# A change to a kernel

A Trainium2 kernel in raw Bass. Each change is traced through the code before it is run; then its result is given, and at the end why.

## The inputs

From the reference program:

~~~python
D_MODEL = 1024
BATCH = 1
SEQ = 512
DEPTH = 4
N_MIXERS = 3
EPS = 1e-6
N_POOL_LAYERS = (DEPTH + 2) // 3
N_GDN_LAYERS = (DEPTH + 1) // 3
N_MLA_LAYERS = DEPTH // 3
POOL_WIDTH = 2 * D_MODEL
POOL_WINDOWS = (2, 4, 8, 16)
POOL_GROUP = POOL_WIDTH // len(POOL_WINDOWS)
GDN_HEADS = 8
GDN_DK = 128
GDN_DV = 256
GDN_CONV = 4
GDN_CHUNK = 64
GDN_QK = GDN_HEADS * GDN_DK
GDN_V = GDN_HEADS * GDN_DV
GDN_CONV_CH = 2 * GDN_QK + GDN_V
GDN_IN = 2 * GDN_QK + 2 * GDN_V + 2 * GDN_HEADS
MLA_HEADS = 16
MLA_NOPE = 128
MLA_ROPE = 64
MLA_V = 128
MLA_Q_LORA = 768
MLA_KV_LORA = 512
MLA_QK = MLA_NOPE + MLA_ROPE
MLA_WIDTH = MLA_HEADS * MLA_V
MLA_IN = MLA_Q_LORA + MLA_KV_LORA + MLA_ROPE + MLA_WIDTH
ROPE_THETA = 10000.0
Q_BLOCK = 128
DEPTH_2 = 2
CHUNK = 64
QBLOCK = 128
MAX_STREAM_OFFSET = 4096
D_SSD = D_MODEL
SSD_HEADDIM = 64
SSD_HEADS = D_SSD // SSD_HEADDIM
SSD_GROUPS = 4
D_STATE = 128
SSD_CONV = 4
SSD_CHUNK = CHUNK
D_CONV = D_MODEL
CONF_KERNEL = 31
DIFF_HEADS = 8
def setup_inputs(seed=0):
    out = dict(first_inputs(seed))
    for name, value in second_inputs(seed + 1).items():
        if name != "x":
            out[name + "_2"] = value
    return out
def setup_inputs(seed=0):
    import zlib
    import numpy as np
    out = dict(_drawn_inputs(seed))
    spreads = {}
    factors = {'pool_scale': 3.197,
     'gdn_norm_g': 4.18,
     'mla_q_norm_g': 8.0,
     'mla_kv_norm_g': 8.0,
     'a_conv_b_2': 2.768,
     'a_d_skip_2': 2.899,
     'a_dw_b_2': 5.383,
     'a_ln_w_2': 4.267,
     'a_ln_b_2': 8.0,
     'c_q_norm_w_2': 5.064,
     'c_k_norm_w_2': 4.475,
     'c_lq1_2': 4.045,
     'c_lk1_2': 7.879,
     'c_lk2_2': 8.0,
     'c_subln_w_2': 3.91}
    for name, (base, spread) in spreads.items():
        noise = np.random.default_rng([zlib.crc32(name.encode()), seed]).standard_normal(out[name].shape)
        drawn = base * np.exp(spread * noise) if base else spread * noise
        out[name] = __import__('jax').numpy.asarray(drawn.astype(out[name].dtype))
    for name, factor in factors.items():
        out[name] = (out[name] * factor).astype(out[name].dtype)
    return out
~~~

## The kernel

This version passes the check below. Parts that the changes do not touch are left out, as marked.

~~~python
import math
from contextlib import ExitStack
import numpy as np
SEQ, D = 512, 1024
P = 128
KD = D // P
EPS = 1e-6
RING = 4
BANKS = 4
SLOT = 1024
DMA_SCRATCH = 1024
LO_PIECE = 256
# ... lines 13 to 25 left out
class Stream:
    def __init__(self, sections):
        self.sec = {}
        slots, banks, tiles, first, next_bank = [0] * RING, [0] * BANKS, 0, 0, 0
# ... lines 30 to 60 left out
    def uses(self, sec, i, j):
        s = self.sec[sec]
        pos, before = s["slot"][j]
# ... lines 64 to 66 left out
    def bank_uses(self, sec, i, j, m):
        s = self.sec[sec]
        b, before, _ = s["tile"][j][m]
# ... lines 70 to 72 left out
        _, _, through = s["tile"][j][m]
# ... lines 74 to 78 left out
        self.at_start, self.after = [], {x: [] for x in flat}
# ... lines 80 to 94 left out
class Steps:
    def __init__(self, sem, counts):
        self.sem, self.counts, self.n = sem, counts, 0
    def turn(self):
        self.n = 0
    def done(self, name):
        self.n += 1
# ... lines 102 to 107 stand in the diff
def program(nc, T, out, counts, layers):
    from concourse import mybir
# ... lines 110 to 126 left out
    with top:
# ... lines 128 to 130 left out
        def sem(name):
            return top.enter_context(nc.semaphore(name))
        def steps(section, *engines):
            return [Steps(sem(f"{section}_{e}"), counts.setdefault((section, e), {})) for e in engines]
        xT = sb("xT", [P, KD, SEQ])
        xh = sb("xh", [P, KD, SEQ], F32R)
        xl = sb("xl", [P, KD, SEQ], F32R)
# ... lines 138 to 140 left out
        R = sb("R", [P, SEQ])
        Rt = sb("Rt", [P, SEQ])
        sq = sb("sq", [P, 2, SEQ])
        cst = sb("cst", [P, 2 * P])
        ident = cst[:, 0:P]
        ones = cst[:, P:2 * P]
        bias = sb("bias", [P, len(BIASES)])
        par = sb("par", [P, PARAMS["end"][1]])
        psum = top.enter_context(nc.psum_tensor("psum", [P, 8, SEQ], F32))
        def gbank(b):
            return psum[:, b, :]
        def wbank(b):
            return psum[:, BANKS + b, :]
        raw_landed = [sem(f"raw_landed{q}") for q in range(RING)]
        hi_ready = [sem(f"hi_ready{q}") for q in range(RING)]
        lo_ready = [sem(f"lo_ready{q}") for q in range(RING)]
        slot_used = [sem(f"slot_used{q}") for q in range(RING)]
        tile_ready = sem("tile_ready")
        bank_taken = [sem(f"bank_taken{b}") for b in range(BANKS)]
        consts_in = sem("consts_in")
        out_stored = sem("out_stored")
# ... lines 162 to 192 left out
        def slot_hi(act, sec, i, j):
# ... lines 194 to 197 left out
            act.activation(whi[:, q, 0:nk * nm * P], raw[:, q, 0:nk * nm * P], ACT.Copy).then_inc(hi_ready[q], 1)
# ... lines 199 to 210 left out
        def product(pe, sec, i, j, m, hi, lo, waits=None, k0=0, k1=None, between=None):
            q = W.pos(sec, j)
            nk, nm = W.sec[sec]["items"][j]
            b = W.bank(sec, j, m)
            k1 = nk if k1 is None else k1
            if m == k0 == 0:
                pe.wait_ge(lo_ready[q], W.uses(sec, i, j) + 2)
            if k0 == 0:
                pe.wait_ge(bank_taken[b], W.bank_uses(sec, i, j, m) + 1)
            for k in range(k0, k1):
                if waits and waits[k]:
                    pe.wait_ge(*waits[k])
                c = (k * nm + m) * P
                pe.matmul(gbank(b), whi[:, q, c:c + P], hi[:, k, :], start=k == 0, stop=False)
                pe.matmul(gbank(b), whi[:, q, c:c + P], lo[:, k, :], start=False, stop=False)
                done = pe.matmul(gbank(b), wlo[:, q, c:c + P], hi[:, k, :], start=False, stop=k == nk - 1)
                if k == nk - 1:
                    done.then_inc(*((slot_used[q], 1) if m == nm - 1 else (tile_ready, 1)))
                if between:
                    between(k)
# ... lines 231 to 235 left out
        def tile_taken(sec, i, j, m):
            return bank_taken[W.bank(sec, j, m)], W.bank_uses(sec, i, j, m) + 2
# ... lines 238 to 241 left out
        def loop(eng, n, body, first=False):
            if first:
                body(0, False)
            if n > 1:
                with eng.Fori(int(first), n - 1) as i:
                    body(i, False)
            body(n - 1, True)
        def param(name):
# ... lines 250 to 255 stand in the diff
            x_landed = [sem(f"x_landed{b}") for b in range(BLOCKS)]
            te, ve = steps("load_x", "tensor", "vector")
# ... lines 258 to 260 left out
                    sp.dma_start(xin[:, :, c], T["x"][0].rearrange("(t p) d -> p t d", p=P)[:, :, c])\
                      .then_inc(x_landed[b], 16)
            def tensor(pe):
                for k in range(KD):
                    pe.wait_ge(x_landed[k * BLOCKS // KD], 16)
                    if k >= BANKS:
                        pe.wait_ge(*ve.at(f"x {k - BANKS}"))
                    for t in range(NCH):
                        last = pe.transpose(wbank(k % BANKS)[:, t * P:(t + 1) * P],
                                            xin[:, t, k * P:(k + 1) * P], ident)
                    last.then_inc(*te.done(f"x {k}"))
            def vector(dve):
# ... lines 273 to 317 stand in the diff
                    if k >= 2:
                        act.wait_ge(*te.at(f"sum {k - 2}"))
                    if k == KD:
                        act.wait_ge(*te.at(f"sum {KD - 1}"))
                        act.activation(Rt[:, :], wbank(0), ACT.Ln, bias=bias[:, 0:1], scale=1.0 / D)\
                           .then_inc(*ae.done("ln 1"))
                        act.wait_ge(*ae.at("ln 1"))
                        act.activation(R[:, :], Rt[:, :], ACT.Exp, scale=-0.5).then_inc(*ae.done("R 1"))
                    if k >= KD:
                        act.wait_ge(*ve.at(f"x {k - KD}"))
                    act.activation(sq[:, k % 2, :], xT[:, k % KD, :], ACT.Square).then_inc(*ae.done(f"square {k}"))
                act.wait_ge(*te.at(f"sum {2 * KD - 1}"))
                act.activation(Rt[:, :], wbank(0), ACT.Ln, bias=bias[:, 0:1], scale=1.0 / D)\
                   .then_inc(*ae.done("ln 2"))
                act.wait_ge(*ae.at("ln 2"))
                act.activation(Rt[:, :], Rt[:, :], ACT.Exp, scale=-0.5).then_inc(*ae.done("R 2"))
            def sum_squares(pe, k):
                pe.wait_ge(*ae.at(f"square {k}"))
                pe.matmul(wbank(0), ones, sq[:, k % 2, :], start=k % KD == 0, stop=k % KD == KD - 1)\
                  .then_inc(*te.done(f"sum {k}"))
            def first_product(pe, sec, i, j):
                product(pe, sec, i, j, 0, xh, xl, [ve.at(f"lo {k}") for k in range(KD)],
                        between=lambda k: sum_squares(pe, k))
            def vector(dve):
                dve.wait_ge(*before)
                dve.tensor_tensor(gains[:, :], gain1, gain2, ALU.mult).then_inc(*ve.done("gains"))
                dve.wait_ge(*ve.at("gains"))
                for k in range(KD):
                    dve.tensor_scalar(xh[:, k, :], xT[:, k, :], gains[:, k:k + 1], None, ALU.mult)\
                       .then_inc(*ve.done(f"hi {k}"))
                    dve.wait_ge(*ve.at(f"hi {k}"))
                    dve.scalar_tensor_tensor(out=xl[:, k, :], in0=xT[:, k, :], scalar=gains[:, k:k + 1],
                                             in1=xh[:, k, :].bitcast(F32), op0=ALU.mult, op1=ALU.subtract)\
                       .then_inc(*ve.done(f"lo {k}"))
                dve.wait_ge(*ae.at("R 1"))
                dve.wait_ge(*ve.at(f"lo {KD - 1}"))
# ... lines 354 to 356 left out
                dve.wait_ge(*ae.at("R 2"))
                dve.wait_ge(*ve.at(f"x {KD - 1}"))
                dve.tensor_tensor(R[:, :], R[:, :], Rt[:, :], ALU.mult).then_inc(*ve.done("R"))
                dve.wait_ge(*ve.at("R"))
# ... lines 361 to 363 left out
        def add_to_x(dve, sec, i, j, tiles):
            for m, t in enumerate(tiles):
                add_tile(dve, sec, i, j, m, t)
        def add_tile(dve, sec, i, j, m, t):
            dve.wait_ge(*tile_done(sec, i, j, m))
            dve.tensor_tensor(xT[:, t, :], tile(sec, j, m), xT[:, t, :], ALU.add).then_inc(*taken(sec, j, m))
        def merge(*parts):
            out = {"steps": {}}
            for e in ("sync", "gpsimd", "scalar", "vector", "tensor"):
                fs = [p[e] for p in parts if e in p]
                if fs:
                    out[e] = (lambda fs: lambda eng: [f(eng) for f in fs] and None)(fs)
                ss = [s for p in parts for s in p.get("steps", {}).get(e, [])]
                if ss:
                    out["steps"][e] = ss
            return out
        def pool_layer(n, l):
            nv = norm(n, param(f"norm_g{(0, 3)[l]}"))
# ... lines 382 to 393 left out
            scale = param(f"pool_scale{l}")
            tables_in = sem(f"pool_tables_in{n}")
            ae, ve = steps(f"pool{n}", "scalar", "vector")
            def out_at(g, m):
                return (secs[g + 1], 0, (10 if g < 3 else 0) + m // 2, m % 2)
            def tables(act):
                act.wait_ge(*x_ready_before)
# ... lines 401 to 407 left out
            def scalar(act):
                for g in range(4):
# ... lines 410 to 412 left out
                    for m in range(G):
                        act.wait_ge(*tile_taken(secs[g], 0, 4 + m, 0))
                        act.activation(gate[:, m, :], gate[:, m, :], ACT.Silu).then_inc(*ae.done(f"silu {m}"))
# ... lines 416 to 421 stand in the diff
                    for m in range(KD):
                        product(pe, *out_at(g, m), yh[:, g % 2], yl[:, g % 2],
                                [ve.at(f"y lo {k}", g) for k in range(G)])
                for g in range(4):
                    for j in range(8):
                        if g == j == 0:
                            nv["first product"](pe, secs[0], 0, 0)
# ... lines 429 to 435 left out
            def vector(dve):
# ... lines 437 to 440 left out
                def take_u(g, m):
                    dve.wait_ge(*tile_done(secs[g], 0, m, 0))
                    if g:
                        dve.wait_ge(*ve.at(f"y lo {m}", g - 1))
                    dve.tensor_tensor(u[:, m, :], tile(secs[g], m, 0), R[:, :], ALU.mult).then_inc(*taken(secs[g], m, 0))
# ... lines 446 to 449 left out
                def pooled(g, pair):
                    w = WINDOWS[g]
                    for m in pair:
                        dve.wait_ge(*tile_taken(secs[g], 0, m, 0))
                        dve.tensor_tensor_scan(cum[:, m % 2, PAD:], onesrow[:, :], u[:, m, :], 0.0,
                                               ALU.mult, ALU.add).then_inc(*ve.done(f"cum {m}"))
                    for m in pair:
                        dve.wait_ge(*ve.at(f"cum {m}", g))
                        dve.tensor_tensor(d[:, m % 2, :], cum[:, m % 2, PAD:], cum[:, m % 2, PAD - w:PAD - w + SEQ],
                                          ALU.subtract).then_inc(*ve.done(f"window {m}"))
# ... lines 460 to 463 left out
                    for m in pair:
                        dve.wait_ge(*ve.at(f"head {m}", g))
                        dve.scalar_tensor_tensor(out=u[:, m, :], in0=d[:, m % 2, :], scalar=1.0 / w, in1=u[:, m, :],
                                                 op0=ALU.mult, op1=ALU.subtract).then_inc(*ve.done(f"p {m}"))
                    for m in pair:
                        dve.wait_ge(*ve.at(f"p {m}", g))
                        dve.tensor_copy(ph[:, m, :], u[:, m, :]).then_inc(*ve.done(f"p hi {m}"))
                    for m in pair:
                        dve.wait_ge(*ve.at(f"p hi {m}", g))
                        dve.tensor_tensor(pl[:, m, :], u[:, m, :], ph[:, m, :].bitcast(F32), ALU.subtract)\
                           .then_inc(*ve.done(f"p lo {m}"))
                def gated(g, m):
# ... lines 476 to 478 left out
                    dve.scalar_tensor_tensor(out=u[:, m, :], in0=tile(at[0], at[2], at[3]),
                                             scalar=scale[:, g * G + m:g * G + m + 1], in1=gate[:, m, :],
                                             op0=ALU.mult, op1=ALU.mult).then_inc(*taken(at[0], at[2], at[3]))
                    dve.wait_ge(*tile_taken(*at))
                    dve.tensor_copy(yh[:, g % 2, m, :], u[:, m, :]).then_inc(*ve.done(f"y hi {m}"))
                    dve.wait_ge(*ve.at(f"y hi {m}", g))
                    dve.tensor_tensor(yl[:, g % 2, m, :], u[:, m, :], yh[:, g % 2, m, :].bitcast(F32), ALU.subtract)\
                       .then_inc(*ve.done(f"y lo {m}"))
# ... lines 487 to 492 stand in the diff
                        take_u(g, m)
# ... lines 494 to 499 left out
                        gated(g, m)
# ... lines 501 to 515 stand in the diff
                    for h in range(2):
                        b = (2 * t + h) % BANKS
                        if 2 * t + h >= BANKS:
                            pe.wait_ge(*ve.at(f"y {t - 2} {h}"))
                        for k in range(4):
                            last = pe.transpose(wbank(b)[:, k * P:(k + 1) * P],
                                                xT[:, 4 * h + k, t * P:(t + 1) * P], ident)
# ... lines 523 to 539 left out
        def even_layer(n, l):
            nv = two_norms(n, param("final_g"), param("a_norm_w"))
            sections = [f"ev_{s}{n}" for s in ("dt", "first", "glu", "ssd", "last", "out")]
            dt_sec, first_sec, glu_sec, sec, last_sec, out_sec = sections
# ... lines 544 to 577 left out
            dtb, alog = param("a_dt_bias"), param("a_a_log")
            conv, dw = param("a_conv"), param("a_dw")
            dskip, snw = param("a_d_skip"), param("a_ssd_norm_w")
            lnw, lnb = param("a_ln_w"), param("a_ln_b")
            mask_in = sem("even_mask_in")
            ab, tb, vbs = steps(f"ev_dt{n}", "scalar", "tensor", "vector")
            ag, vg = steps(f"ev_glu{n}", "scalar", "vector")
            ap_, vp = steps(f"ev_prep{n}", "scalar", "vector")
# ... lines 586 to 592 stand in the diff
                return ap.rearrange("p (c n) -> p c n", c=NCH)
            def at(ap, i, per, k=0, w=1):
                return ap[:, ds(i * per + k, w)] if not isinstance(i, int) else ap[:, i * per + k:i * per + k + w]
            def dt_take(dve):
                dve.wait_ge(*tile_done(dt_sec, 0, 0, 0))
                dve.tensor_tensor(tmp[0], tile(dt_sec, 0, 0), R[:, :], ALU.mult).then_inc(*taken(dt_sec, 0, 0))
                dve.memset(Q[:, :], 0.0).then_inc(*vbs.done("Q zero"))
                dve.memset(ue[:, 0:PADU], 0.0).then_inc(*vbs.done("pad of ue"))
                dve.memset(uk[:, :, 0:PADU], 0.0).then_inc(*vbs.done("pads of uk"))
                dve.wait_ge(*vbs.at("pads of uk"))
            def dt_vector(dve):
                q = tmp[0][h16]
                dve.wait_ge(*tile_taken(dt_sec, 0, 0, 0))
# ... lines 606 to 616 left out
                dve.wait_ge(*ab.at("ln u"))
                dve.wait_ge(*vbs.at("1/den"))
                dve.tensor_tensor(tmp[3][h16], tmp[3][h16], tmp[4][h16], ALU.mult).then_inc(*vbs.done("ln/den"))
                dve.wait_ge(*vbs.at("ln/den"))
# ... lines 621 to 630 left out
                dve.memset(tmp[5], 1.0).then_inc(*vbs.done("ones"))
                dve.wait_ge(*vbs.at("ones"))
# ... lines 633 to 636 left out
                for c in range(NCH):
                    s = slice(c * P, (c + 1) * P)
                    dve.wait_ge(*vbs.at(f"cumsum {c}"))
                    dve.tensor_scalar(tmp[4][cs16, s], Q[cs16, s], Q[cs16, c * P + P - 1:(c + 1) * P], None,
                                      ALU.subtract).then_inc(*vbs.done(f"cs-last {c}"))
                dve.tensor_copy(small_[h16, 64:68], Q[cs16, P - 1::P]).then_inc(*vbs.done("last"))
# ... lines 643 to 1056 left out
            def vector(dve):
# ... lines 1058 to 1077 left out
                def out_turn(i, last):
# ... lines 1079 to 1082 left out
                    else:
                        out_vector(dve, 2 * i + 2, 0, lambda m: add_tile(dve, out_sec, i, 2 + m // 4, m % 4, m))
                loop(dve, 2, out_turn)
            def tables(act):
                act.wait_ge(*x_ready_before)
                act.dma_start(mU[:, :], T["gdn_masks"][:, 0:P]).then_inc(mask_in, 16)
            def sync(sp):
                for s in sections:
                    load_slots(s)(sp)
# ... lines 1092 to 1104 stand in the diff
            pre = sb("pre", [P, 4, 3 + SEQ])
            gp = sb("gp", [P, 2, SEQ])
# ... lines 1107 to 1137 left out
            ng = param("gdn_norm_g")
            dtb, alog = param("gdn_dt_bias"), param("gdn_a_log")
# ... lines 1140 to 1142 left out
                [masks[:, 3 + s, :] for s in range(3)]
            masks_in = sem("gdn_masks_in")
# ... lines 1145 to 1151 stand in the diff
                return ap.unsqueeze(1).to_broadcast([P, NCH, P])
            def each(q, i, width=P):
# ... lines 1154 to 1158 left out
            def gate_vector(dve):
                dve.wait_ge(*tile_done(gate_sec, 0, 0, 0))
                dve.tensor_tensor(tmp[0], tile(gate_sec, 0, 0), R[:, :], ALU.mult).then_inc(*taken(gate_sec, 0, 0))
                dve.memset(onesrow[:, :], 1.0).then_inc(*vbs.done("ones"))
                dve.memset(Q[:, :], 0.0).then_inc(*vbs.done("Q zero"))
                dve.wait_ge(*tile_taken(gate_sec, 0, 0, 0))
# ... lines 1165 to 1179 left out
                dve.wait_ge(*ab.at("ln u"))
                dve.wait_ge(*vbs.at("1/den"))
                dve.tensor_tensor(tmp[3][a8], tmp[3][a8], tmp[4][a8], ALU.mult).then_inc(*vbs.done("ln/den"))
                dve.wait_ge(*vbs.at("ln/den"))
# ... lines 1184 to 1422 left out
            def work_vector(dve, i, evac, fill):
# ... lines 1424 to 1508 left out
                for d in range(2):
                    dve.wait_ge(*ae.at(f"o square {d}", i))
# ... lines 1511 to 1519 left out
                for d in range(2):
                    dve.wait_ge(*ve.at(f"y {d}", i))
                    dve.tensor_copy(yh[:, d, :], yf[:, d, :]).then_inc(*ve.done(f"y hi {d}"))
                for d in range(2):
                    dve.wait_ge(*ve.at(f"y hi {d}", i))
                    dve.tensor_tensor(yl[:, d, :], yf[:, d, :], yh[:, d, :].bitcast(F32), ALU.subtract)\
                       .then_inc(*ve.done(f"y lo {d}"))
            def pieces(pe, s, i):
                for t in range(6):
                    for k in range(KD):
                        product(pe, s, i, t, 0, xh, xl, None, k, k + 1)
                        yield
# ... lines 1532 to 1537 stand in the diff
                    dve.wait_ge(*tile_done(s, i, *at))
                    dve.tensor_tensor(xT[:, m, :], tile(s, *at), xT[:, m, :], ALU.add).then_inc(*taken(s, *at))
                return add
            def tensor(pe):
                nv["first product"](pe, gate_sec, 0, 0)
                rest = pieces(pe, first_sec, 0)
                for _ in range((BANKS - 1) * KD):
# ... lines 1545 to 1559 left out
            def scalar(act):
# ... lines 1561 to 1572 left out
                    for j in (6, 7):
                        hi_after(act, sec, i, j, last)
# ... lines 1575 to 1580 stand in the diff
                for t in range(4):
                    evacuate(dve, first_sec, 0, t, 0)
# ... lines 1583 to 1587 left out
                def turn(i, last):
# ... lines 1589 to 1597 left out
                    normalize(dve, i + 1)
                    for m in range(4, 8):
# ... lines 1600 to 1607 stand in the diff
            def sync(sp):
                for s in (gate_sec, first_sec, sec, last_sec):
                    load_slots(s)(sp)
# ... lines 1611 to 1620 stand in the diff
                dve.tensor_copy(a, pos_i).then_inc(*st.done("pos"))
                dve.wait_ge(*st.at("pos"))
# ... lines 1623 to 1633 left out
            else:
# ... lines 1635 to 1638 left out
                act.activation(cosT, m, ACT.Sin, scale=-1.0, bias=bias[:, 2:3]).then_inc(*sa.done("cos"))
        def mla_layer(n, l):
            nv = norm(n, param("norm_g2"))
            c_sec, first_sec, sec, last_sec = f"mla_c{n}", f"mla_first{n}", f"mla{n}", f"mla_last{n}"
            PAIRS, CQ, CKV = 8, 6, 4
# ... lines 1644 to 1674 left out
            xr, xt = sq[:, 0, :], sq[:, 1, :]
            pos_in = sem("mla_pos_in")
            gq, gkv = param("mla_q_norm_g"), param("mla_kv_norm_g")
# ... lines 1678 to 1684 stand in the diff
            def c_slot(t):
                return t if t < CKV else t + 1
            def c_vector(dve):
# ... lines 1688 to 1690 left out
                rotary_tables(dve, None, vbs, ab, "vector", pos_i, cosT[:, :], sinT[:, :], tmp, param("mla_inv"),
# ... lines 1692 to 1696 left out
                def operand(t):
                    q = t >= CKV
                    hi, lo = (qh[:, t - CKV, :], ql[:, t - CKV, :]) if q else (kh[:, t, :], kl[:, t, :])
# ... lines 1700 to 1703 left out
                    dve.tensor_copy(hi, c[:, t, :]).then_inc(*vbs.done(f"c hi {t}"))
                    dve.wait_ge(*vbs.at(f"c hi {t}"))
                    dve.tensor_tensor(lo, c[:, t, :], hi.bitcast(F32), ALU.subtract).then_inc(*vbs.done(f"c lo {t}"))
# ... lines 1707 to 1709 left out
                dve.tensor_tensor(krx, tile(c_sec, CKV, 0), R[:, :], ALU.mult).then_inc(*taken(c_sec, CKV, 0))
# ... lines 1711 to 1714 left out
                dve.wait_ge(*tile_taken(c_sec, 0, CKV, 0))
# ... lines 1716 to 1727 left out
                dve.wait_ge(*vbs.at(f"c lo {CQ + CKV - 1}"))
                dve.memset(qrz[:, :, :], 0.0).then_inc(*vbs.done("q rope 0"))
                dve.wait_ge(*vbs.at("q rope 0"))
            def c_scalar(act):
                rotary_tables(None, act, vbs, ab, "scalar", pos_i, cosT[:, :], sinT[:, :], tmp, None, "scalar")
                for j in range(CKV + 1 + CQ):
# ... lines 1734 to 1737 left out
                    if t >= 2:
                        act.wait_ge(*tb.at(f"sum {t - 2}"))
# ... lines 1740 to 1769 left out
            def in_pieces(pe, s, i, waits=False):
                for t, (j, m) in enumerate(TILES):
                    nk = W.sec[s]["items"][j][0]
                    hi, lo = (kh, kl) if j < 2 else (qh, ql) if j < 5 else (xh, xl)
# ... lines 1774 to 1871 left out
            def work_vector(dve, i, evac):
# ... lines 1873 to 1877 left out
                def normalize(x):
# ... lines 1879 to 1881 left out
                    dve.reciprocal(ri[:, x:x + 1], rs[:, x:x + 1]).then_inc(*ve.done(f"1/sum {x}"))
                    dve.wait_ge(*ve.at(f"1/sum {x}", i))
# ... lines 1884 to 1895 left out
                for hd in range(2):
# ... lines 1897 to 1907 left out
                    dve.tensor_copy(yh[:, hd, :], prob[:, hd, 0:SEQ]).then_inc(*ve.done(f"y hi {hd}"))
                    dve.wait_ge(*ve.at(f"y hi {hd}", i))
                    dve.tensor_tensor(yl[:, hd, :], prob[:, hd, 0:SEQ], yh[:, hd, :].bitcast(F32), ALU.subtract)\
                       .then_inc(*ve.done(f"y lo {hd}"))
                evac(0)
                evac(1)
# ... lines 1914 to 1919 stand in the diff
                    pass
                prep_tensor(pe, first_sec, 0, 0)
# ... lines 1922 to 1931 left out
            def scalar(act):
# ... lines 1933 to 1947 left out
                    for j in (7, 8):
                        hi_after(act, sec, i, j, last)
# ... lines 1950 to 1955 stand in the diff
                for x in range(2):
                    evac_gate(dve, first_sec, 0, x)
                prep_vector(dve, first_sec, 0, 0)
                def turn(i, last):
                    work_vector(dve, i, lambda x: evac_gate(dve, sec, i, x))
                    prep_vector(dve, sec, i, i + 1)
                    for j in (7, 8):
# ... lines 1963 to 1970 stand in the diff
                act.dma_start(mk[:, :, :], T["mla_masks"].rearrange("p (k n) -> p k n", k=2)).then_inc(pos_in, 16)
            def sync(sp):
                for s in (c_sec, first_sec, sec, last_sec):
                    load_slots(s)(sp)
# ... lines 1975 to 1984 stand in the diff
            PAIRS = 4
            SCALE = 64 ** -0.5
# ... lines 1987 to 2010 left out
            pos_in = sem("odd_pos_in")
            wq, wk, subln = param("c_q_norm_w"), param("c_k_norm_w"), param("c_subln_w")
            lams = param("c_lams")
# ... lines 2014 to 2020 stand in the diff
            def tables_vector(dve):
                dve.memset(qz[:, :, :, :], 0.0).then_inc(*vbs.done("q 0"))
# ... lines 2023 to 2025 left out
                rotary_tables(dve, None, vbs, ab, "vector", pos_i, cosT[:, :], sinT[:, :], tmp, param("odd_inv"),
# ... lines 2027 to 2031 left out
                dve.tensor_tensor(lam[:, 5:6], lam[:, 3:4], lam[:, 2:3], ALU.subtract).then_inc(*vbs.done("diff"))
# ... lines 2033 to 2051 left out
            def evac(dve, s, i, t):
# ... lines 2053 to 2055 left out
                dve.tensor_tensor(dst[t], tile(s, j, 0), R[:, :], ALU.mult).then_inc(*taken(s, j, 0))
            def prep_tensor_a(pe, h):
                tp.turn()
                pe.wait_ge(*ve.at("y gated 1", h, 1))
                for x in range(4):
                    pe.wait_ge(*ap_.at(f"square {x}", h))
                    pe.matmul(wbank(x), halves, rr[:, x, :], start=True, stop=True).then_inc(*tp.done(f"sum {x}"))
# ... lines 2063 to 2066 left out
            def prep_scalar(act, s, i, h):
                ap_.turn()
                for x in range(4):
                    act.wait_ge(*tile_taken(s, i, 2 + x, 0))
                    if x == 0:
                        act.wait_ge(*vp.at("rope 3", h, 1))
                    act.activation(rr[:, x, :], xq[:, x, :], ACT.Square).then_inc(*ap_.done(f"square {x}"))
                for x in range(4):
                    act.wait_ge(*tp.at(f"sum {x}", h))
# ... lines 2076 to 2300 left out
            def tables(act):
                act.wait_ge(*x_ready_before)
                act.dma_start(pos_i, T["positions_2"].to_broadcast([P, SEQ])).then_inc(pos_in, 16)
                act.dma_start(mk[:, :, :], T["odd_masks"].rearrange("p (k n) -> p k n", k=3)).then_inc(pos_in, 16)
            def sync(sp):
                for s in (first_sec, sec, last_sec):
                    load_slots(s)(sp)
# ... lines 2308 to 2317 stand in the diff
        small = []
        small.append((cst[:, :], T["consts"]))
        small.append((par[:, :], T["params"]))
        for n, (kind, j) in enumerate(plan):
            with ExitStack() as mine:
                area[0] = mine
                stages.append(STAGE[kind](n, j))
            area[0] = top
        def credit(eng, engine):
            for st in stages:
                for s in st.get("steps", {}).get(engine, []):
                    eng.sem_inc(s.sem, s.counts.get("per turn", 1))
# ... lines 2330 to 2524 left out
    at, parts = 0, small_parameters(A)
# ... lines 2526 to 2559 left out
def kernel(**inputs):
# ... lines 2561 to 2566 left out
    counts = {}
# ... lines 2568 to 2576 left out
~~~

## The check

Each version is built for the chip and then run in the instruction-level simulator with its race detector on. The run must end, and the outputs must be finite and agree with the reference within bounds. A version can fail by a data race, a semaphore race, a deadlock, NaN or inf, wrong values, a read of memory that it has not written, or a refusal by the build. The simulator fills memory that was never written with NaN and refuses most reads of bytes that still belong to an earlier tile.

## Change 1, to the kernel above

~~~diff
--- before.py
+++ after.py
@@ -102,6 +102,8 @@
         assert self.counts.setdefault(name, self.n) == self.n, name
         self.counts["per turn"] = max(self.counts.get("per turn", 0), self.n)
         return self.sem, 1
+    def of(self, name):
+        return self.sem, self.counts.get(name, 1)
     def at(self, name, i=0, ago=0):
         per = self.counts.get("per turn", 1)
         return self.sem, self.counts.get(name, 1) + (i - ago + 1) * per
@@ -250,6 +252,7 @@
             c0, c1 = PARAMS[name]
             return par[:, c0:c1]
         x_ready = []
+        tails = {}
         def load_x(n, j):
             xin = sb("xin", [P, NCH, D])
             BLOCKS = 4
@@ -273,45 +276,82 @@
                 for k in range(KD):
                     dve.wait_ge(*te.at(f"x {k}"))
                     dve.tensor_copy(xT[:, k, :], wbank(k % BANKS)).then_inc(*ve.done(f"x {k}"))
-            x_ready.append(ve.at(f"x {KD - 1}"))
+                    behind("vector", dve, n, k)
+            x_ready.append([ve.at(f"x {k}") for k in range(KD)])
             return {"sync": sync, "tensor": tensor, "vector": vector, "steps": {"tensor": [te], "vector": [ve]}}
-        def norm(n, gain):
+        def norm(n, gain, summed=False):
             ae, te, ve = steps(f"norm{n}", "scalar", "tensor", "vector")
             before = x_ready[-1]
+            then = []
+            emitted = {"scalar": 0, "vector": 0, "tensor": 0}
+            def tile_scalar(act, m):
+                emitted["scalar"] = m + 1
+                act.wait_ge(*before[m])
+                act.activation(xh[:, m, :], xT[:, m, :], ACT.Copy, scale=gain[:, m:m + 1]).then_inc(*ae.done(f"hi {m}"))
+                if m >= 2:
+                    act.wait_ge(*(ve.of(f"summed {max(1, m - 2)}") if summed else te.of(f"sum {m - 2}")))
+                act.activation(sq[:, m % 2, :], xT[:, m, :], ACT.Square).then_inc(*ae.done(f"square {m}"))
+            def lo(dve, k):
+                dve.wait_ge(*before[k])
+                dve.wait_ge(*ae.of(f"hi {k}"))
+                dve.scalar_tensor_tensor(out=xl[:, k, :], in0=xT[:, k, :], scalar=gain[:, k:k + 1],
+                                         in1=xh[:, k, :].bitcast(F32), op0=ALU.mult, op1=ALU.subtract)\
+                   .then_inc(*ve.done(f"lo {k}"))
+            def tile_vector(dve, m):
+                emitted["vector"] = m + 1
+                if m:
+                    lo(dve, m - 1)
+                if summed and m >= 2:
+                    dve.wait_ge(*ae.of(f"square {m - 1}"))
+                    if m > 2:
+                        dve.wait_ge(*ve.of(f"summed {m - 2}"))
+                    dve.tensor_tensor(Rt[:, :], sq[:, 0, :] if m == 2 else Rt[:, :], sq[:, (m - 1) % 2, :], ALU.add)\
+                       .then_inc(*ve.done(f"summed {m - 1}"))
+            def sum_squares(pe, k):
+                emitted["tensor"] = k + 1
+                pe.wait_ge(*ae.of(f"square {k}"))
+                pe.matmul(wbank(0), ones, sq[:, k % 2, :], start=k == 0, stop=k == KD - 1).then_inc(*te.done(f"sum {k}"))
+            def tile_tensor(pe, m):
+                if not summed and m >= 3:
+                    sum_squares(pe, m - 3)
             def scalar(act):
-                act.wait_ge(*before)
-                for k in range(KD):
-                    if k >= 2:
-                        act.wait_ge(*te.at(f"sum {k - 2}"))
-                    act.activation(sq[:, k % 2, :], xT[:, k, :], ACT.Square).then_inc(*ae.done(f"square {k}"))
-                act.wait_ge(*te.at(f"sum {KD - 1}"))
+                for m in range(emitted["scalar"], KD):
+                    tile_scalar(act, m)
+                for load in then:
+                    load(act)
+                act.wait_ge(*te.of(f"sum {KD - 1}"))
                 act.activation(Rt[:, :], wbank(0), ACT.Ln, bias=bias[:, 0:1], scale=1.0 / D)\
                    .then_inc(*ae.done("ln"))
-                act.wait_ge(*ae.at("ln"))
+                act.wait_ge(*ae.of("ln"))
                 act.activation(R[:, :], Rt[:, :], ACT.Exp, scale=-0.5).then_inc(*ae.done("R"))
-            def sum_squares(pe, k):
-                pe.wait_ge(*ae.at(f"square {k}"))
-                pe.matmul(wbank(0), ones, sq[:, k % 2, :], start=k == 0, stop=k == KD - 1)\
-                  .then_inc(*te.done(f"sum {k}"))
             def first_product(pe, sec, i, j):
-                product(pe, sec, i, j, 0, xh, xl, [ve.at(f"lo {k}") for k in range(KD)],
-                        between=lambda k: sum_squares(pe, k))
+                first = emitted["tensor"]
+                def between(k):
+                    if not summed and k >= first:
+                        sum_squares(pe, k)
+                for k in range(KD):
+                    product(pe, sec, i, j, 0, xh, xl, [ve.of(f"lo {k}") for k in range(KD)], k, k + 1)
+                    between(k)
+                if summed:
+                    pe.wait_ge(*ve.of(f"summed {KD - 2}"))
+                    pe.matmul(wbank(0), ones, Rt[:, :], start=True, stop=False)
+                    pe.wait_ge(*ae.of(f"square {KD - 1}"))
+                    pe.matmul(wbank(0), ones, sq[:, (KD - 1) % 2, :], start=False, stop=True)\
+                      .then_inc(*te.done(f"sum {KD - 1}"))
             def vector(dve):
-                dve.wait_ge(*before)
-                for k in range(KD):
-                    dve.tensor_scalar(xh[:, k, :], xT[:, k, :], gain[:, k:k + 1], None, ALU.mult)\
-                       .then_inc(*ve.done(f"hi {k}"))
-                    dve.wait_ge(*ve.at(f"hi {k}"))
-                    dve.scalar_tensor_tensor(out=xl[:, k, :], in0=xT[:, k, :], scalar=gain[:, k:k + 1],
-                                             in1=xh[:, k, :].bitcast(F32), op0=ALU.mult, op1=ALU.subtract)\
-                       .then_inc(*ve.done(f"lo {k}"))
-                dve.wait_ge(*ae.at("R"))
-            return {"scalar": scalar, "vector": vector, "steps": {"scalar": [ae], "tensor": [te], "vector": [ve]},
-                    "first product": first_product}
+                for m in range(emitted["vector"], KD):
+                    tile_vector(dve, m)
+                lo(dve, KD - 1)
+                dve.wait_ge(*ae.of("R"))
+            tails[n] = {"scalar": tile_scalar, "vector": tile_vector, "tensor": tile_tensor}
+            return {"scalar": scalar, "vector": vector, "first product": first_product, "then": then}
+        def behind(engine, eng, n, m):
+            if n + 1 in tails:
+                tails[n + 1][engine](eng, m)
         def two_norms(n, gain1, gain2):
             ae, te, ve = steps(f"norms{n}", "scalar", "tensor", "vector")
             gains = sb("gains", [P, KD])
-            before = x_ready[-1]
+            before = x_ready[-1][-1]
             def scalar(act):
                 act.wait_ge(*before)
                 for k in range(2 * KD):
@@ -416,6 +456,8 @@
                     for j in range(8, len(W.sec[secs[g]]["items"])):
                         hi_after(act, secs[g], 0, j, True)
                 for j in range(4):
+                    for m in (2 * j, 2 * j + 1):
+                        behind("scalar", act, n, m)
                     hi_after(act, secs[4], 0, j, True)
             def tensor(pe):
                 def out_products(g):
@@ -487,6 +529,8 @@
                 def add_out(g):
                     for m in range(KD):
                         add_tile(dve, *out_at(g, m), m)
+                        if g == 3:
+                            behind("vector", dve, n, m)
                 for g in range(4):
                     ve.turn()
                     for m in range(G):
@@ -501,15 +545,16 @@
                     if g:
                         add_out(g - 1)
                 add_out(3)
-            x_ready_before = x_ready[-1]
-            x_ready.append(tile_taken(*out_at(3, KD - 1)))
+            x_ready_before = x_ready[-1][-1]
+            x_ready.append([tile_taken(*out_at(3, m)) for m in range(KD)])
             me = {"sync": sync, "gpsimd": gpsimd, "scalar": scalar, "tensor": tensor, "vector": vector,
                   "steps": {"scalar": [ae], "vector": [ve]}}
-            return merge({"scalar": tables}, nv, me)
+            nv["then"].append(tables)
+            return merge(nv, me)
         def store_x(n, l):
             y = sb("y", [P, 2, D])
             te, ve = steps("store_x", "tensor", "vector")
-            before = x_ready[-1]
+            before = x_ready[-1][-1]
             def tensor(pe):
                 pe.wait_ge(*before)
                 for t in range(NCH):
@@ -586,7 +631,7 @@
             ae, te, ve = steps(sec, "scalar", "tensor", "vector")
             al, tl, vl = steps(f"ev_ln{n}", "scalar", "tensor", "vector")
             az, vz = steps(f"ev_z{n}", "scalar", "vector")
-            x_ready_before = x_ready[-1]
+            x_ready_before = x_ready[-1][-1]
             h16 = slice(0, 16)
             cs16 = slice(32, 48)
             def chunks(ap):
@@ -1092,13 +1137,13 @@
             def gpsimd(pool):
                 for s in sections:
                     split_slots(s)(pool)
-            x_ready.append(tile_taken(out_sec, 1, 3, 3))
+            x_ready.append([tile_taken(out_sec, 1, 2 + m // 4, m % 4) for m in range(KD)])
             me = {"sync": sync, "gpsimd": gpsimd, "scalar": scalar, "tensor": tensor, "vector": vector,
                   "steps": {"scalar": [ab, ag, ap_, ae, al, az], "tensor": [tb, te, tl],
                             "vector": [vbs, vg, vp, ve, vl, vz]}}
             return merge({"scalar": tables}, nv, me)
         def gdn_layer(n, l):
-            nv = norm(n, param("norm_g1"))
+            nv = norm(n, param("norm_g1"), True)
             gate_sec, first_sec, sec, last_sec = f"gdn_ba{n}", f"gdn_first{n}", f"gdn{n}", f"gdn_last{n}"
             H, DK = 8, 128
             DV = 256
@@ -1145,7 +1190,7 @@
             ab, tb, vbs = steps(f"gdn_gate{n}", "scalar", "tensor", "vector")
             ap_, tp, vp = steps(f"gdn_prep{n}", "scalar", "tensor", "vector")
             ae, te, ve = steps(sec, "scalar", "tensor", "vector")
-            x_ready_before = x_ready[-1]
+            x_ready_before = x_ready[-1][-1]
             def chunks(ap):
                 return ap.rearrange("p (c n) -> p c n", c=NCH)
             def over(ap):
@@ -1532,6 +1577,8 @@
             def out_tensor(pe, s, i, h, j):
                 for m in range(KD):
                     product(pe, s, i, j + m // 4, m % 4, yh, yl, [ve.at(f"y lo {k}", h) for k in range(2)])
+                    if s == last_sec:
+                        behind("tensor", pe, n, m)
             def adds_of(dve, s, i, j):
                 def add(m):
                     at = (j + m // 4, m % 4)
@@ -1575,6 +1622,8 @@
                 loop(act, H - 1, turn)
                 work_scalar(act, H - 1, lambda k: None)
                 for j in (0, 1):
+                    for m in range(4 * j, 4 * j + 4):
+                        behind("scalar", act, n, m)
                     hi_after(act, last_sec, 0, j, True)
             def vector(dve):
                 gate_vector(dve)
@@ -1600,8 +1649,9 @@
                         add(m)
                 loop(dve, H - 1, turn)
                 work_vector(dve, H - 1, lambda t: None, lambda: None)
-                for j in (0, 1):
-                    add_to_x(dve, last_sec, 0, j, range(4 * j, 4 * j + 4))
+                for m in range(KD):
+                    add_tile(dve, last_sec, 0, m // 4, m % 4, m)
+                    behind("vector", dve, n, m)
             def tables(act):
                 act.wait_ge(*x_ready_before)
                 act.dma_start(masks[:, :, :], T["gdn_masks"].rearrange("p (k n) -> p k n", k=6)).then_inc(masks_in, 16)
@@ -1611,10 +1661,11 @@
             def gpsimd(pool):
                 for s in (gate_sec, first_sec, sec, last_sec):
                     split_slots(s)(pool)
-            x_ready.append(tile_taken(last_sec, 0, 1, 3))
+            x_ready.append([tile_taken(last_sec, 0, m // 4, m % 4) for m in range(KD)])
             me = {"sync": sync, "gpsimd": gpsimd, "scalar": scalar, "tensor": tensor, "vector": vector,
                   "steps": {"scalar": [ab, ap_, ae], "tensor": [tb, tp, te], "vector": [vbs, vp, ve]}}
-            return merge({"scalar": tables}, nv, me)
+            nv["then"].append(tables)
+            return merge(nv, me)
         def rotary_tables(dve, act, st, sa, which, pos_i, cosT, sinT, tmp, inv, engine):
             a, k, m = tmp
             if engine == "vector":
@@ -1678,7 +1729,7 @@
             ab, tb, vbs = steps(f"mla_c{n}", "scalar", "tensor", "vector")
             ap_, tp, vp = steps(f"mla_prep{n}", "scalar", "tensor", "vector")
             ae, te, ve = steps(sec, "scalar", "tensor", "vector")
-            x_ready_before = x_ready[-1]
+            x_ready_before = x_ready[-1][-1]
             TILES = [(0, 0), (0, 1), (1, 0), (1, 1), (2, 0), (3, 0), (4, 0), (5, 0), (6, 0)]
             off_q = [sum(range(t + 1)) * P for t in range(NCH)]
             off_k = [sum(NCH - u for u in range(t)) * P for t in range(NCH)]
@@ -1914,6 +1965,8 @@
             def out_tensor(pe, s, i, h, j):
                 for m in range(KD):
                     product(pe, s, i, j + m // 4, m % 4, yh, yl, [ve.at(f"y lo {k}", h) for k in range(2)])
+                    if s == last_sec:
+                        behind("tensor", pe, n, m)
             def tensor(pe):
                 c_tensor(pe)
                 for _ in in_pieces(pe, first_sec, 0, True):
@@ -1950,6 +2003,8 @@
                 loop(act, PAIRS - 1, turn)
                 work_scalar(act, PAIRS - 1, lambda t: None, lambda j: None)
                 for j in (0, 1):
+                    for m in range(4 * j, 4 * j + 4):
+                        behind("scalar", act, n, m)
                     hi_after(act, last_sec, 0, j, True)
             def vector(dve):
                 c_vector(dve)
@@ -1963,8 +2018,9 @@
                         add_to_x(dve, sec, i, j, range(4 * (j - 7), 4 * (j - 7) + 4))
                 loop(dve, PAIRS - 1, turn)
                 work_vector(dve, PAIRS - 1, lambda x: None)
-                for j in (0, 1):
-                    add_to_x(dve, last_sec, 0, j, range(4 * j, 4 * j + 4))
+                for m in range(KD):
+                    add_tile(dve, last_sec, 0, m // 4, m % 4, m)
+                    behind("vector", dve, n, m)
             def tables(act):
                 act.wait_ge(*x_ready_before)
                 act.dma_start(pos_i, T["positions"].to_broadcast([P, SEQ])).then_inc(pos_in, 16)
@@ -1975,10 +2031,11 @@
             def gpsimd(pool):
                 for s in (c_sec, first_sec, sec, last_sec):
                     split_slots(s)(pool)
-            x_ready.append(tile_taken(last_sec, 0, 1, 3))
+            x_ready.append([tile_taken(last_sec, 0, m // 4, m % 4) for m in range(KD)])
             me = {"sync": sync, "gpsimd": gpsimd, "scalar": scalar, "tensor": tensor, "vector": vector,
                   "steps": {"scalar": [ab, ap_, ae], "tensor": [tb, tp, te], "vector": [vbs, vp, ve]}}
-            return merge({"scalar": tables}, nv, me)
+            nv["then"].append(tables)
+            return merge(nv, me)
         def odd_layer(n, l):
             nv = norm(n, param("c_norm_w"))
             first_sec, sec, last_sec = f"odd_first{n}", f"odd{n}", f"odd_last{n}"
@@ -2014,7 +2071,7 @@
             ab, tb, vbs = steps(f"odd_tables{n}", "scalar", "tensor", "vector")
             ap_, tp, vp = steps(f"odd_prep{n}", "scalar", "tensor", "vector")
             ae, te, ve = steps(sec, "scalar", "tensor", "vector")
-            x_ready_before = x_ready[-1]
+            x_ready_before = x_ready[-1][-1]
             off_q = [sum(range(t + 1)) * P for t in range(NCH)]
             off_k = [sum(NCH - u for u in range(t)) * P for t in range(NCH)]
             X = [(hd, t, m) for hd in range(2) for t in range(NCH) for m in range(2)]
@@ -2308,10 +2365,11 @@
             def gpsimd(pool):
                 for s in (first_sec, sec, last_sec):
                     split_slots(s)(pool)
-            x_ready.append(tile_taken(last_sec, 0, 1, 3))
+            x_ready.append([tile_taken(last_sec, 0, m // 4, m % 4) for m in range(KD)])
             me = {"sync": sync, "gpsimd": gpsimd, "scalar": scalar, "tensor": tensor, "vector": vector,
                   "steps": {"scalar": [ab, ap_, ae], "tensor": [tb, tp, te], "vector": [vbs, vp, ve]}}
-            return merge({"scalar": tables}, nv, me)
+            nv["then"].append(tables)
+            return merge(nv, me)
         STAGE = {"load": load_x, "pool": pool_layer, "gdn": gdn_layer, "mla": mla_layer, "even": even_layer,
                  "odd": odd_layer, "store": store_x}
         stages = []
~~~

### Trace

1. The diff in order.
   - `Steps.of`: the plain count of a name, without the turn credit that `at` adds.
   - `tails = {}`: per stage number, three emitters that the stage before calls through `behind`.
   - `load_x`: DVE calls `behind("vector", dve, n, k)` after each copy out of `wbank(k % BANKS)`; `x_ready` becomes a list of eight waits.
   - `norm`: split per tile. ACT writes `xh` and `sq`, DVE writes `xl` and, if `summed`, `Rt`; PE sums into `wbank(0)`. The gate on the last x tile becomes one per tile. Its steps leave the credit list.
   - `two_norms`, `x_ready_before`, `store_x`: `[-1][-1]`.
   - pool, gdn, mla: `behind` calls in their tails, per-tile `x_ready`, `tables` moved into `nv["then"]`. gdn passes `summed=True`.
   - even: a list for `x_ready`. odd: `then`.

2. `of` against `credit`. `at(name)` with i=0 gives count + per, and `credit` adds `per` to each semaphore listed in "steps". `norm` now returns no "steps", and all its own waits use `of`. Example: `te.of("sum 0")` is 1 on an uncredited semaphore. `two_norms` keeps `at`, and its return lies outside the hunk. The values agree.

3. New operands. `act.activation(xh[:, m, :], xT[:, m, :], ACT.Copy, scale=gain[:, m:m + 1])` reads fp32 SBUF with a [128,1] scale and writes `xh`. The Trainium skill's ScalarE page allows per-partition pointer scales. `slot_hi` also writes a hi operand by `ACT.Copy`. `lo` subtracts that `xh` after `ae.of(f"hi {k}")`, so written before read. Where `par` is first waited for is left out.

4. The summed chain, used by gdn behind pool. Scalar m=0 and 1 fill `sq[0]` and `sq[1]`. m=2 and m=3 wait `summed 1`, m=4 waits `summed 2`, m=7 waits `summed 5`. DVE at m=2 waits `square 1` and writes `Rt = sq0 + sq1`; since ACT finishes square 0 before square 1, both are present. At m=3 it waits `summed 1` and adds `sq[0]` (square 2). At m=7 it adds `sq[0]` (square 6) as `summed 6`. PE adds `Rt` and `sq[1]` (square 7) in `first_product`. Every overwrite of `sq` follows its read; `Ln` into `Rt` follows `sum 7`. Closed by `max(1, m - 2)` and `te.of(f"sum {KD - 1}")`.

5. Can that tail lock up? Pool scalar emits tiles 2j and 2j+1, then `hi_after(secs[4], 0, j, True)`. DVE at m=3 waits `hi 2`, which sits behind `hi_after` of j=0. The body of `hi_after` is left out; if it waits for item 0's slot, that needs products 0 and 1, and those tiles were already added on DVE at m=0 and 1. The next trips repeat the pattern. No cycle in the printed lines.

6. gdn into mla, not summed. After product m=3 PE emits sum 0; after m=7, sum 4. `first_product` takes `first = 5` and emits sums 5, 6, 7 after k=5, 6, 7. Scalar m=6 waits sum 4 and m=7 waits sum 5. Product k=5 needs `lo 5`, which needs `hi 5`, which precedes both. `hi 7` also precedes the wait inside scalar m=7. For `lo 7`, sum 5 lets square 7 finish. No cycle.
   - Is `wbank(0)` free at sum 0 there? Sum 0 waits `square 0`, issued on ACT after `work_scalar`, which waits the DVE add of tile 0, issued after `work_vector`. Earlier readers on both engines are behind it (the Trainium skill's PSUM page calls those queues strict FIFO). This closes by `act.wait_ge(*before[m])`. mla into pool has the same shape, and its `xr, xt = sq` users on DVE also precede the add.

7. load into pool is the different case: `load_x` has no scalar part and its `tensor` calls no `behind`. Its PE uses `wbank(k % BANKS)` for k=0..7, so `wbank(0)` holds tile 0, then tile 4. Waits on reuse: k=4 waits `x 0`, and k=7 waits `x 3`. After k=7 the load's PE work is over, with tiles 4 to 7 possibly still in banks 0 to 3.
   - DVE by hand: x 0; x 1, lo 0; x 2, lo 1; x 3, lo 2; x 4, lo 3; and so on.
   - ACT by hand, in pool: hi 0, square 0, hi 1, square 1, hi 2, wait sum 0. `hi 0` waits only `before[0]`, which is `x 0`.

8. Question: what keeps PE's sum 0 out of `wbank(0)` until DVE has copied tile 4? `first` is 0 here, so `first_product` runs product k=0 and then `sum_squares(pe, 0)`.
   - Product k=0 waits `lo_ready[q]`, `bank_taken[b]` and `ve.of("lo 0")`. `lo 0` is issued on DVE between x 1 and x 2, well before x 4.
   - `pe.wait_ge(*ae.of(f"square {k}"))` with k=0 needs only x 0 and ACT's first two operations.
   - The last wait in the load's PE stream was `x 3`, at k=7.
   - The weight and `gbank` waits concern `whi`/`wlo` and banks 0 to 3 of `psum`, not `wbank`.
   So `pe.matmul(wbank(0), ones, sq[:, 0, :], start=True, ...)` may run once x 3, lo 0 and square 0 are done. DVE still has lo 2 (which waits `hi 2`) and then `dve.tensor_copy(xT[:, 4, :], wbank(0))`.

9. Could a hidden wait order them? The removed scalar gate `act.wait_ge(*before)` meant x 7, so square 0 came after every copy. Now `before[0]` is x 0. Between the load's last transpose and the first product, lines 429 to 435 come after that call in pool's `tensor`, and `nv` has no "tensor" entry. The printed PE path carries no wait on `x 4`. The write after read on `wbank(0)` is unordered: a matmul write against a DVE read of the same bank and quadrants, which the Trainium skill's PSUM page names a collision when simultaneous. If the write comes first, tile 4 of `xT` receives square sums.

10. Does that stage lock up first? `hi 2` precedes ACT's wait on sum 0, so `lo 2` proceeds and DVE reaches x 4. PE's k=7 transpose needs x 3, which DVE gives before lo 2. Sum 0 then frees ACT, and `hi 3` frees lo 3. It moves on, so no deadlock stands ahead of the race.

11. Remaining places. Even's list uses `tile_taken(out_sec, 1, 2 + m // 4, m % 4)`, matching `add_tile` in `out_turn`; m=7 gives (3, 3) as before. odd has nothing emitted ahead, so its three streams run from tile 0. The previous layer's products on `xh`/`xl` finish before the last-section adds that gate the new writes, because matmuls complete in program order.

12. Weighing: the tails at pool, gdn and mla close, while the first norm, behind `load_x`, lost the gate that protected `wbank(0)`. The pair DVE read of tile 4 and PE write of sum 0 is unordered on every schedule and comes at the start of the program, so a detector of unordered accesses should report it. Wrong values would be its possible consequence and rank second. Only an unseen wait could save it. The forecast is a data race.

Verdict before the run: it fails with a data race (chance of passing: 6 in 100).

### Result

The version failed with a data race.

~~~text
PsumBankConflict: PSUM bank conflict (core 0): PE WRITE(psum) and the earlier DVE READ(psum) both use PSUM bank 4, partitions 0-31, and nothing orders them: the earlier instruction is DVE instruction #8 and engine PE is only synchronized with DVE instructions through #6.
Prior Instruction I-4541 : DVE TensorCopy wait:S[load_x_tensor]>=13 out=[dt.float32@xT_set+2048:[[4096, 128], [1, 512]]] in=[dt.float32@psum_set+2048:[[4096, 128], [1, 512]]]  update:S[load_x_vector]++1
Current Instruction I-9653 :  PE Matmult wait:S[norm1_scalar]>=2 out=[dt.float32@psum_set+2048:[[4096, 128], [1, 512]]] in=[dt.float32@sq_set:[[1024, 128], [1, 512]], dt.float32@cst_set+128:[[256, 128], [1, 128]]] start_tensor_calc=True stop_tensor_calc=False tile_size=(128, 128) tile_position=(0, 0)  update:S[norm1_tensor]++1
~~~

## Trying a fix

Steps 8 and 9 found it. Bank 4 is `wbank(0)`; `load_x_tensor>=13` is count 5 plus credit 8, the copy `x 4`. DVE #6 is `x 3`, #8 `x 4`; `norm1_scalar>=2` is `square 0`. PE needs a wait on `x 4`.

~~~diff
--- before.py
+++ after.py
@@ -273,4 +273,5 @@
                                             xin[:, t, k * P:(k + 1) * P], ident)
                     last.then_inc(*te.done(f"x {k}"))
+                pe.wait_ge(*ve.at(f"x {KD - BANKS}"))
             def vector(dve):
                 for k in range(KD):
~~~

The wait puts sum 0 after the last load read of `wbank(0)`. It adds no cycle: `x 4` needs only `lo 2` and `hi 2`, and ACT issues `hi 2` before waiting for sum 0. A wait on `x 5` would deadlock through `lo 3` and `hi 3`. Copies 5 to 7 read other banks, and `lo 7` orders them before later use. The chief risk is a second fault in later tails, hidden by this early stop. Chance of passing: 79 in 100.

The patched version passed the check.

The pass confirms that ordering sum 0 behind `x 4` ends this conflict and that no fault showed in the later tails; the patched version was not run on a chip. "`x 4` needs only `lo 2` and `hi 2`" is too narrow: the copy also waits `te.at` for its own transposes. The patch cures the fault, but product k=0, which uses no `wbank`, now also waits for `x 4`.

## Why change 1 failed

The deciding rule, no two engines in one bank and quadrant without an order, is in the message. The PSUM page named in step 9 agrees: a colliding PE write and DVE read raise `PSUM_COLLISION`, and the read mostly returns wrong data. Before the change, `act.wait_ge(*before)` put square 0, hence sum 0, behind all eight copies. A chip is exposed too (not run).

The trace in hindsight. Steps 7 to 9 decided it, and they hold. The message also settles step 9's doubt, since the unprinted PE lines added no wait on x 4. Wrong tile 4 values, ranked second in step 12, would be a possible consequence of the same pair (not run), and the patched version orders that pair. The patched version keeps the tails of steps 4 to 6, and its run in the simulator showed no fault in them. One sentence of step 6 is wrong about what it serves: `lo 7` does not need square 7, since `lo` waits only for `before[7]` and `hi 7`; it is sum 7 that needs square 7, which sum 5 lets run. Step 5 rested on the left-out body of `hi_after`, and step 3 left the first wait for `par` open; the pass shows no fault at either, without showing those lines.

To carry over. When one wait for the last tile is split into a wait per tile, list every buffer the old wait also protected, above all PSUM banks the previous stage still has to drain, and check that each early write avoids them or is ordered after their last read.
